# A change to a kernel

A Trainium2 kernel in Tile for eight cores. Each change is traced through the code before it is run; then its result is given, and at the end why.

## The inputs

From the reference program:

~~~python
D_MODEL = 1024
BATCH = 1
SEQ = 256
DEPTH = 2
GRID_W = 64
CTX_LEN = 256
ROPE_BASE = 10000.0
ROPE_DIM = 64
ROPE_FREQS = ROPE_DIM // 4
NORM_EPS = 1e-6
MASK_VALUE = -1e30
DIFF_HEADS = 4
DIFF_DIM = 64
DIFF_VDIM = 2 * DIFF_DIM
DIFF_QBLOCK = 128
HGRN_HEADS = 4
HGRN_DK = 128
HGRN_DV = 128
HGRN_CHUNK = 64
SWA_Q_HEADS = 8
SWA_KV_HEADS = 2
SWA_GROUP = SWA_Q_HEADS // SWA_KV_HEADS
SWA_DIM = 64
WINDOW = 128
SWA_BLOCK = 128
BRANCH_WIDTH = 512
N_BRANCHES = 3
D_FF = 4 * D_MODEL
SPLIT_SIZES = (DIFF_HEADS * 2 * DIFF_DIM, DIFF_HEADS * 2 * DIFF_DIM, DIFF_HEADS * DIFF_VDIM,
               HGRN_HEADS * HGRN_DK, HGRN_HEADS * HGRN_DK, HGRN_HEADS * HGRN_DK,
               HGRN_HEADS * HGRN_DV, HGRN_HEADS * HGRN_DV,
               SWA_Q_HEADS * SWA_DIM, SWA_KV_HEADS * SWA_DIM, SWA_KV_HEADS * SWA_DIM,
               N_BRANCHES * D_MODEL)
IN_WIDTH = sum(SPLIT_SIZES)
F32 = jnp.float32
kernel_name = "hybrid_diffattn_hgrn2_swa_dit"
def setup_float32(seed: int = 0) -> dict:
    key = jax.random.key(0)
    ks = jax.random.split(key, 17)
    def nrm(k, shape, scale):
        return jax.random.normal(k, shape, F32) * scale
    return {
        "x": nrm(ks[0], (BATCH, SEQ, D_MODEL), 1.0),
        "c": nrm(ks[1], (BATCH, D_MODEL), 1.0),
        "ctx": nrm(ks[2], (BATCH, CTX_LEN, D_MODEL), 1.0),
        "c_ctx": nrm(ks[3], (D_MODEL,), 1.0),
        "w_ada": nrm(ks[4], (DEPTH, D_MODEL, 6 * D_MODEL), 0.5 * D_MODEL ** -0.5),
        "b_ada": nrm(ks[5], (DEPTH, 6 * D_MODEL), 0.01),
        "norm_g": 1.0 + nrm(ks[6], (DEPTH, 4, D_MODEL), 0.02),
        "w_in": nrm(ks[7], (DEPTH, D_MODEL, IN_WIDTH), D_MODEL ** -0.5),
        "diff_lambda": nrm(ks[8], (DEPTH, 4, DIFF_DIM), 0.1),
        "diff_subln": 1.0 + nrm(ks[9], (DEPTH, DIFF_VDIM), 0.02),
        "hgrn_lb": nrm(ks[10], (DEPTH, 2, HGRN_HEADS * HGRN_DK), 0.1),
        "hgrn_norm": 1.0 + nrm(ks[11], (DEPTH, HGRN_DV), 0.02),
        "swa_sink": nrm(ks[12], (DEPTH, SWA_Q_HEADS), 0.5),
        "w_branch": nrm(ks[13], (DEPTH, N_BRANCHES, BRANCH_WIDTH, D_MODEL), BRANCH_WIDTH ** -0.5),
        "w_out": nrm(ks[14], (DEPTH, D_MODEL, D_MODEL), D_MODEL ** -0.5),
        "w_mlp_up": nrm(ks[15], (DEPTH, D_MODEL, D_FF), D_MODEL ** -0.5),
        "w_mlp_down": nrm(ks[16], (DEPTH, D_FF, D_MODEL), D_FF ** -0.5),
    }
def setup_float32(seed=0):
    import zlib
    import numpy as np
    out = dict(_drawn_inputs(seed))
    spreads = {}
    factors = {'norm_g': 3.203,
     'diff_lambda': 4.901,
     'diff_subln': 8.0,
     'hgrn_lb': 8.0,
     'hgrn_norm': 8.0,
     'swa_sink': 8.0}
    for name, (base, spread) in spreads.items():
        noise = np.random.default_rng([zlib.crc32(name.encode()), seed]).standard_normal(out[name].shape)
        drawn = base * np.exp(spread * noise) if base else spread * noise
        out[name] = __import__('jax').numpy.asarray(drawn.astype(out[name].dtype))
    for name, factor in factors.items():
        out[name] = (out[name] * factor).astype(out[name].dtype)
    return out
def setup_inputs():
    return {k: jnp.asarray(v).astype(jnp.bfloat16) for k, v in setup_float32(0).items()}
~~~

## The kernel

This version passes the check below. Parts that the changes do not touch are left out, as marked.

~~~python
import math
import numpy as np
import ml_dtypes
import concourse.bass as bass
import concourse.tile as tile
from concourse import mybir
BF = mybir.dt.bfloat16
F32 = mybir.dt.float32
F16 = mybir.dt.float16
U16 = mybir.dt.uint16
ACT = mybir.ActivationFunctionType
OP = mybir.AluOpType
# ... lines 13 to 17 left out
def _consts():
# ... lines 19 to 40 left out
        same = (s // (2 * m)) == (t // (2 * m))
# ... lines 42 to 46 left out
    same = (s // 4) == (t // 4)
# ... lines 48 to 50 left out
    mats.append(w)
    masks.append((same & (s <= t)).astype(np.float32))
    fwd = np.stack(mats + masks, axis=1)
    bwd = fwd[::-1, :, ::-1]
    cdir = np.stack([fwd, bwd]).reshape(2, P, 14 * P)
    cf = ((idx[:, None] % 32 == idx[None, :] % 32) & (idx[:, None] // 64 == idx[None, :] // 64)).astype(np.float32) / 1024
    fl = np.zeros((2, P, 8), np.float32)
    fl[0, :, 0] = 1.0
    fl[1, :, 1] = 1.0
    for d in range(2):
        fl[d, :, 4:8] = [d, 1 - d, 1 - d, d]
    ind = np.zeros((P, 2, 32), np.float32)
    for b_ in range(2):
        ind[idx, b_, 2 * (idx % 16) + b_] = 1.0
    ind = ind.reshape(P, 64)
# ... lines 66 to 71 stand in the diff
        self.t = 0.0
        self.end = 0.0
        self.pe_end = 0.0
    def op(self, eng, cost):
        ready = self.t if eng == "PE" else max(self.t, self.pe_end)
        start = max(self.free[eng], ready)
        self.free[eng] = start + cost
        end = start + cost + 0.15
        self.end = max(self.end, end)
        if eng == "PE":
            self.pe_end = max(self.pe_end, end)
# ... lines 83 to 89 stand in the diff
        self._e, self._c, self._n = eng, clock, name
    def __getattr__(self, nm):
        f = getattr(self._e, nm)
        def call(*a, **k):
            out = k.get("out", a[0] if a else None)
            if out is not None and hasattr(out, "shape"):
                n = 1
                for d in list(out.shape)[1:]:
                    n *= d
                wide = any(getattr(x, "dtype", None) == F32 for x in list(a) + list(k.values()))
                if self._n == "PE":
                    f32 = getattr(k.get("rhs"), "dtype", None) == F32
                    c = max(n, 56) * 0.0005 * (4 if f32 else 1) * (0.5 if out.shape[0] <= 64 else 1)
                elif self._n == "ACT":
                    c = 0.1 + 0.00083 * n + (0.093 if "accum_out" in k else 0) + (1.3 if nm == "preload_act_table_set" else 0)
                else:
                    c = 0.07 + n * (0.00105 if wide else 0.0005)
                self._c.op(self._n, c)
            return f(*a, **k)
        return call
def kernel(tc, ins, outs):
    nc = tc.nc
    G = nc.gpsimd
    clock = Clock()
    V, S, T = Meter(nc.vector, clock, "DVE"), Meter(nc.scalar, clock, "ACT"), Meter(nc.tensor, clock, "PE")
    cbf_d, cdir_d, cf_d, fl_d, ind_d = [nc.inline_tensor(a, name=n) for a, n in zip(_consts(), ("cbf", "cdir", "cff", "cfl", "cind"))]
    pid = nc.sync.partition_id()
    hd = pid // 2
    dr = pid % 2
# ... lines 119 to 125 stand in the diff
        def bc(a, axis, n):
            a = a.unsqueeze(axis)
            shp = list(a.shape)
            shp[axis] = n
            return a.to_broadcast(shp)
        def dma(out, in_, gate=None):
            r = nc.sync.dma_start(out=out, in_=in_)
            if gate is not None:
                tc.add_manual_dep(r.ins, gate.ins.name, mybir.DependencyInfo(mybir.DependencyClass.Sync, mybir.DependencyReason.DATA), reason="prefetch window")
            return r
        def adma(out, in_):
            return nc.scalar.dma_start(out=out, in_=in_)
        NAT = "natural_log_exp_and_others"
        cb = wp.tile([128, 1280], BF, name="cb")
        prc = wp.tile([16, 128], BF, name="prc")
# ... lines 141 to 161 left out
        def load_win(l, part, w=None, gate=None):
            if w is None:
# ... lines 164 to 173 left out
            for dst, c0, off, n in parts[part]:
                dma(out=dst[:, :, c0:c0 + n], in_=src[:, :, bass.ds(off, n)], gate=gate)
# ... lines 176 to 187 left out
        t1 = ps(BF)
# ... lines 189 to 198 left out
        def ada_cols(ws):
            t = ps()
# ... lines 201 to 207 left out
        def exchange(pairs, **pat):
# ... lines 209 to 214 left out
            clock.free["POOL"] = clock.end = max(clock.free["POOL"], clock.t, clock.end) + 1.6 + nb / 360e3
# ... lines 216 to 219 left out
        def mod_tables(raw, l, ch, n, name):
            sh = wp.tile([128, 8, 2], F32, name=f"sh{name}")
            gs = wp.tile([128, 8, 2], F32, name=f"gs{name}")
            o = l * 48 + ch * 8
            last["mod"] = V.tensor_tensor(out=sh[:], in0=raw[:, 0:8, :], in1=bc(bT[:, o:o + 8], 2, 2), op=OP.add)
            V.tensor_tensor(out=gs[:], in0=raw[:, 8:16, :], in1=bc(bT[:, o + 8:o + 16], 2, 2), op=OP.add)
            g = l * 32 + n * 8
            V.scalar_tensor_tensor(out=gs[:], in0=gs[:], scalar=1.0, in1=bc(gT[:, g:g + 8], 2, 2), op0=OP.add, op1=OP.mult)
            return gs, sh
        mods = {}
        last = {}
# ... lines 231 to 242 left out
        def in_sq(i, eng):
            if eng is S:
# ... lines 245 to 254 left out
        def in_transpose(s):
            tt = []
            for q in range(4):
                t = ps()
# ... lines 259 to 265 left out
        def in_mod(s, tt):
            gs, sh = mods[0, 0]
            for kk in (0, 4, 1, 5, 2, 6, 3, 7):
                src = tt[kk // 2][:, (kk % 2) * 256:(kk % 2) * 256 + 256]
                k = KC[kk]
                if kk >= 4:
                    S.activation(out=h0[s][:, kk, :], in_=src, func=ACT.Identity, scale=gs[:, k, s:s + 1], bias=sh[:, k, s:s + 1])
                else:
                    V.tensor_scalar(out=h0[s][:, kk, :], in0=src, scalar1=gs[:, k, s:s + 1], scalar2=sh[:, k, s:s + 1], op0=OP.mult, op1=OP.add)
# ... lines 275 to 283 left out
        t1 = ps(BF)
# ... lines 285 to 294 left out
        load_win(0, 1, win[0], gate=gate0)
# ... lines 296 to 300 left out
        def load_mlp(l, gate=None):
            up = wp.tile([128, 8, 512], BF, name="up")
            dn = wp.tile([128, 4, 1024], BF, name="dn")
            dma(out=up[:], in_=ins["w_mlp_up"][l, :, bass.ds(pid * 512, 512)].rearrange("(k p) f -> p k f", p=128), gate=gate)
            dma(out=dn[:], in_=ins["w_mlp_down"][l, bass.ds(pid * 512, 512), :].rearrange("(k p) f -> p k f", p=128), gate=gate)
            return up, dn
        def load_merge(l):
            wb = wp.tile([128, 12, 1024], BF, name="wb", tag="wb")
            wo = wp.tile([128, 8, 1024], BF, name="wo", tag="wo")
            def part(js, gate=None):
                for j in js:
                    if j < 3:
                        dma(out=wb[:, 4 * j:4 * j + 4, :], in_=ins["w_branch"][l, j].rearrange("(k p) f -> p k f", p=128), gate=gate)
                    else:
# ... lines 315 to 321 stand in the diff
        for l in range(2):
            dma(out=sink[:, l:l + 1], in_=ins["swa_sink"][l, bass.ds(pid, 1)].partition_broadcast(128))
            dma(out=lbr[:, l, :], in_=ins["hgrn_lb"][l, bass.ds(dr, 1), bass.ds(hd * 128, 128)].rearrange("o f -> (o f)").partition_broadcast(128))
        wad0 = [ap.tile([128, 4, 512], BF, name=f"wad0{q}", tag=f"snd{q}") for q in range(2)]
        wad1 = [ap.tile([128, 4, 512], BF, name=f"wad1{q}", tag=f"hTb{q}") for q in range(2)]
        wad2 = [ap.tile([128, 4, 256], BF, name=f"wad2{q}", tag=f"at{q}") for q in range(2)]
        for w, l, off in ((wad0, 0, pid * 512 + 2048), (wad1, 1, pid * 768)):
            for q in range(2):
                dma(out=w[q][:], in_=ins["w_ada"][l, q * 512:(q + 1) * 512, bass.ds(off, 512)].rearrange("(k p) f -> p k f", p=128))
        for q in range(2):
            dma(out=wad2[q][:], in_=ins["w_ada"][1, q * 512:(q + 1) * 512, bass.ds(pid * 768 + 512, 256)].rearrange("(k p) f -> p k f", p=128))
        for h in range(2):
            for q, nm in enumerate(("ctx", "x")):
                dma(out=xs[q * 64 + h * 32:q * 64 + h * 32 + 32, :], in_=ins[nm][0, bass.ds(pid * 32, 32), h * 512:(h + 1) * 512])
        dma(out=cf[:], in_=cf_d[:, :])
        dma(out=eb[:], in_=ind_d.rearrange("p (b m) -> p b m", b=2))
# ... lines 338 to 347 stand in the diff
        lbd = wp.tile([128, 128], F32, name="lbd")
        lb1 = wp.tile([128, 128], F32, name="lb1")
        olb1 = wp.tile([128, 128], F32, name="olb1")
        ysc = wp.tile([128, 4], F32, name="ysc")
        def scalars():
            V.tensor_copy(out=sinkf[:], in_=sink[:])
            gdone["sink"] = clock.end
            for l in range(2):
                V.tensor_tensor(out=lamp[:, l], in0=lamr[:, l, 0::2, :], in1=lamr[:, l, 1::2, :], op=OP.mult)
            V.tensor_reduce(out=lams[:], in_=lamp[:].rearrange("p l v d -> p (l v) d"), axis=AX.X, op=OP.add)
            S.activation(out=lame[:], in_=lams[:], func=ACT.Exp)
            yield
            for l in range(2):
                li = 0.8 - 0.6 * math.exp(-0.3 * l)
# ... lines 362 to 364 left out
            gdone["sgn"] = clock.end
            yield
        def bounds():
# ... lines 368 to 373 left out
            gdone["lb"] = clock.end
        def readout_scales():
            t = ps(BF)
            T.transpose(out=t[:, 0:68], in_=pr2[:], identity=ident[0:68, 0:68])
            V.tensor_copy(out=gT[:, 64:68], in_=t[:, 64:68])
            for l in range(2):
                li = 0.8 - 0.6 * math.exp(-0.3 * l)
                V.tensor_scalar(out=ysc[:, 2 * l:2 * l + 1], in0=gT[:, 64 + l:65 + l], scalar1=0.5 * (1.0 - li), scalar2=None, op0=OP.mult)
                V.tensor_scalar(out=ysc[:, 2 * l + 1:2 * l + 2], in0=gT[:, 66 + l:67 + l], scalar1=0.25, scalar2=None, op0=OP.mult)
            gdone["ysc"] = clock.end
        xr = ap.tile([128, 512], F32, name="xr")
        ROWS = {(0, 1): slice(0, 128), (0,): slice(0, 64), (1,): slice(64, 128)}
        def stats_of(sg):
            R = ROWS[sg]
            st = kp.tile([128, 4], F32, name=f"st{sg[-1]}")
# ... lines 389 to 391 left out
        def residual(sg, y, g2, st, norm=True):
# ... lines 393 to 401 left out
            t = ps()[R]
            T.matmul(t[:, 0:1], lhsT=pair(R), rhs=st[R, 0:1], start=True, stop=True)
            r = kp.tile([128, 4], F32, name=f"rstd{q}")[R]
            if norm:
# ... lines 406 to 409 left out
                t2 = ps()[R]
# ... lines 411 to 413 left out
            r2 = kp.tile([128, 1], F32, name=f"r2{q}")
# ... lines 415 to 425 left out
        def exchange_h(sg, xb, r2, gs_sh, tag):
            R = ROWS[sg]
            P = 64 * len(sg)
            gs, sh = gs_sh
            dg = kp.tile([128, 128], BF, name=f"dg{sg[0]}")
            V.tensor_scalar(out=dg[R, R], in0=ident[R, R], scalar1=r2[R, :], scalar2=None, op0=OP.mult)
            t = ps()
# ... lines 433 to 442 left out
            def mul(q, e):
                V.tensor_tensor(out=tmp[q][:, 2 * e:2 * e + 2], in0=tv[:, 2 * e:2 * e + 2, sg.index(q)], in1=pj(gs, e, q), op=OP.mult)
            def add(q, e):
                last["h"] = V.tensor_tensor(out=mine[q][:, 2 * e:2 * e + 2], in0=tmp[q][:, 2 * e:2 * e + 2], in1=pj(sh, e, q), op=OP.add)
# ... lines 447 to 455 left out
        def ada_rest():
# ... lines 457 to 460 left out
            last["ada"] = V.tensor_copy(out=m1[:], in_=ada_cols(tiles_of(wad1, 4) + tiles_of(wad2, 2))[:, 0:12])
# ... lines 462 to 470 left out
        def mod_rest(l, n):
# ... lines 472 to 475 left out
            gq = kp.tile([128, 8, ns], F32, name="gq_")
            V.tensor_tensor(out=gq[:], in0=chunk(l, ch)[:, :, sg[0]:2], in1=bc(bT[:, o:o + 8], 2, ns), op=OP.add)
            gb = kp.tile([128, 8, ns, 32], BF, name="gb")
# ... lines 479 to 481 left out
            t = ps()
# ... lines 483 to 498 left out
        gdone = {}
        streams = []
        def spawn(g, prio, delay=0.0):
            streams.append([max(clock.t, clock.end) + delay, prio, g, False])
        def chain(*gens):
            for g in gens:
                yield from g
        def mixer(l, hs, post):
# ... lines 507 to 509 left out
            NQ = 4 - i0
# ... lines 511 to 525 left out
            gs = ap.tile([128, 8, 3, NQ * 16], BF, name="gs", tag="gs")
            gr = ap.tile([128, 8, 3, NQ * 16], BF, name="gr", tag="gr")
# ... lines 528 to 535 left out
            def mark(k):
                done[k] = max(clock.t, clock.end)
            def need(*keys):
                both = lambda: {**gdone, **done}
                while not all(k in both() for k in keys):
                    yield BLOCK
                d = both()
                clock.t = max([clock.t] + [d[k] for k in keys])
            def projT(c0, sg, w=wT, width=128):
                t = ps()
# ... lines 546 to 550 left out
            def z_proj(q):
                t = ps()
# ... lines 553 to 556 left out
            def z_chain(sg):
# ... lines 558 to 573 left out
                for q in sg:
# ... lines 575 to 577 left out
                    else:
                        kr = ap.tile([128, 512], F32, name="kr")
                        S.activation(out=u[:, sl], in_=u[:, sl], func=ACT.Ln, bias=1.0)
                        S.activation(out=kr[:, sl], in_=zf[:, sl], func=ACT.Exp, scale=-1.0)
                        V.tensor_tensor(out=nf[:, sl], in0=L1[:, sl], in1=u[:, sl], op=OP.subtract)
                        V.tensor_tensor(out=v3(kn[:, sl]), in0=v3(kr[:, sl]), in1=bc(olb1[:], 1, 2), op=OP.mult)
                    mark(("z", q))
                yield
            def kn_T(sg):
                t = ps(BF)
                o = sg[0] * 256
                n = len(sg) * 256
                for i in range(n // 128):
                    T.transpose(out=t[:, i * 128:(i + 1) * 128], in_=kn[:, o + i * 128:o + (i + 1) * 128], identity=ident)
                V.tensor_copy(out=kTt[:, o:o + n], in_=t[:, 0:n])
# ... lines 593 to 599 stand in the diff
                return c_
            def hq_proj():
                t = projT(256, qs)
                tq = ap.tile([128, 512], F32, name="tq", tag="kr")
                if full:
                    yield from need(("z", 0), ("z", 1))
                    S.activation(out=tq[:, 0:nq], in_=t[:, 0:nq], func=ACT.Tanh, scale=0.5)
                    V.scalar_tensor_tensor(out=qh[:, 0:nq], in0=tq[:, 0:nq], scalar=1.0, in1=t[:, 0:nq], op0=OP.add, op1=OP.mult)
                else:
                    c_ = sigmoid(t, nq, "q")
                    yield
                    S.activation(out=tq[:, 0:nq], in_=c_[:, 0:nq], func=ACT.Exp, scale=-1.0)
                    V.scalar_tensor_tensor(out=qh[:, 0:nq], in0=tq[:, 0:nq], scalar=2.0, in1=t[:, 0:nq], op0=OP.mult, op1=OP.mult)
                mark("qh")
                yield
            def rotary(raw, c0, sg, scale, key):
# ... lines 616 to 620 left out
                if 1 in sg:
                    lo = o + n - 256
                    t2 = ps()
                    T.matmul(t2[:, 0:256], lhsT=swapm, rhs=raw[:, lo:lo + 256], start=True, stop=True)
                    rs = kp.tile([128, 256], BF, name="rs")
                    rc = kp.tile([128, 256], BF, name="rc")
                    V.tensor_tensor(out=rc[:], in0=raw[:, lo:lo + 256], in1=cosT, op=OP.mult)
                    V.tensor_tensor(out=rs[:], in0=t2[:, 0:256], in1=sinT, op=OP.mult)
                    V.tensor_tensor(out=raw[:, lo:lo + 256], in0=rc[:], in1=rs[:], op=OP.add)
                for q in sg:
                    mark((key, q))
                yield
            def values(sg, which=("hv", "dv", "sv")):
                for c0, w, nm in ((128, 128, "hv"), (256, 128, "dv"), (384, 64, "sv")):
                    t = ps()
                    i_ = [2 * q + e for q in sg for e in range(2)]
                    for kk in range(8):
# ... lines 638 to 648 stand in the diff
                    i = i0 + n_
                    for k in range(8):
                        T.matmul(t[:, n_ * 64:(n_ + 1) * 64], lhsT=hs[i // 2][:, k, i % 2::2], rhs=wN[:, KC[k], 448:512], start=k == 0, stop=k == 7)
                gt_ = ap.tile([128, 256], F32, name="gt_")
                m = nq // 2
                yo = Y[:, :, 320:384]
                f3 = lambda a: a.rearrange("p (i f) -> p i f", f=64)
                if full:
                    S.activation(out=gt_[:, 0:m], in_=t[:, 0:m], func=ACT.Tanh, scale=0.5)
                    V.scalar_tensor_tensor(out=yo, in0=f3(gt_[:, 0:m]), scalar=1.0, in1=f3(t[:, 0:m]), op0=OP.add, op1=OP.mult)
                else:
                    c_ = sigmoid(t, m, "g")
                    yield
                    S.activation(out=gt_[:, 0:m], in_=c_[:, 0:m], func=ACT.Exp, scale=-1.0)
                    V.scalar_tensor_tensor(out=yo, in0=f3(gt_[:, 0:m]), scalar=2.0, in1=f3(t[:, 0:m]), op0=OP.mult, op1=OP.mult)
                mark("g")
                yield
            def m_gate(j):
                t = ps()
                for q in qs:
                    o = (q - qs[0]) * 256
# ... lines 670 to 676 stand in the diff
                    last["proj"] = S.activation(out=go, in_=v4(t[:, 0:nq]), func=ACT.Tanh, scale=0.5)
                else:
# ... lines 679 to 690 stand in the diff
                    merge_w[1][2]((4,), gate=last["proj"])
                mark("sent")
                print("VT sent", l, clock.end)
                yield
            def decay(w):
                t = ps()
                for n_ in range(NQ):
                    i = i0 + n_
                    T.matmul(t[:, n_ * 128:(n_ + 1) * 128], lhsT=nf[:, i * 128:(i + 1) * 128], rhs=cd[:, w, :], start=True, stop=True)
                return t
            def states():
                yield from need(("z", 0), ("z", 1), ("hv", 0), ("hv", 1))
                t = ps()
                T.matmul(t[:], lhsT=cd[:, 1, :], rhs=nf[:], start=True, stop=True)
                tt_ = ps()
# ... lines 706 to 708 left out
                al = kp.tile([128, 4], F32, name="al")
# ... lines 710 to 713 left out
                gk = ps()
# ... lines 715 to 726 left out
                V.tensor_scalar(out=s2[:, 1, :], in0=sg[:, 2, :], scalar1=fw, scalar2=None, op0=OP.mult)
                yield
                V.scalar_tensor_tensor(out=sc[:], in0=sg[:, 1, :], scalar=al[:, 0:1], in1=sc[:], op0=OP.mult, op1=OP.add)
                V.scalar_tensor_tensor(out=St[:, 2, :], in0=sc[:], scalar=al[:, 3:4], in1=s2[:, 0, :], op0=OP.mult, op1=OP.add)
                V.scalar_tensor_tensor(out=St[:, 3, :], in0=sc[:], scalar=al[:, 2:3], in1=s2[:, 1, :], op0=OP.mult, op1=OP.add)
                mark("St")
                yield
            def qdecay():
                yield from need(("z", 1), "qh")
                t = decay(0)
                S.activation(out=qd[:, 0:nq], in_=t[:, 0:nq], func=ACT.Exp)
                yield
                V.tensor_tensor(out=qd[:, 0:nq], in0=qd[:, 0:nq], in1=qh[:, 0:nq], op=OP.mult)
                mark("qd")
                yield
# ... lines 742 to 756 stand in the diff
                g = ps()
                for n_ in range(NQ):
                    sl = slice(n_ * 128, (n_ + 1) * 128)
                    T.matmul(g[:, sl], lhsT=xk[:, sl], rhs=xq[:, sl], start=True, stop=True)
                yield
                V.copy_predicated(out=Am[:, 0:nq].rearrange("p (i f) -> p i f", f=128), mask=bc(cd[:, 8 + lev, :].bitcast(U16), 1, NQ), data=g[:, 0:nq].rearrange("p (i f) -> p i f", f=128))
                mark(("lev", lev))
                yield
            def hgrn_out(q):
                t = ps()
                for e in range(2):
                    n_ = 2 * (q - qs[0]) + e
                    for c in range(2):
                        o0 = ((q - qs[0]) * 2 + c) * 128 + e
                        sl = slice(o0, o0 + 127, 2)
# ... lines 772 to 776 left out
                last["y"] = S.activation(out=Y[:, n_:n_ + 2, 128:256], in_=t[:, 0:256].rearrange("p (i f) -> p i f", f=128), func=ACT.Copy, scale=0.5)
            def attn(n_, m):
# ... lines 779 to 781 left out
                yield from need(("q", i // 2), *[("k", q) for q in ks])
                pr = slice(m * 64, m * 64 + 64)
                t = ps()
# ... lines 785 to 789 left out
                nm = qp.tile([128, 1], F32, name="nm")
                sm = qp.tile([128, 1], F32, name="sm")
                rc = qp.tile([128, 1], F32, name="rc_")
# ... lines 793 to 795 left out
                else:
                    yield from need("sink")
                    mx = qp.tile([128, 1], F32, name="mx")
# ... lines 799 to 801 left out
                pb = qp.tile([128, 512], BF, name="pb")
                S.activation(out=pb[:, 0:nk], in_=t[:, 0:nk], func=ACT.Exp, bias=nm[:], accum_out=sm[:])
                if m == 1:
                    se = qp.tile([128, 1], F32, name="se")
                    S.activation(out=se[:], in_=sinkf[:, l:l + 1], func=ACT.Exp, bias=nm[:])
                yield
                if m == 0:
                    yield from need("sgn")
# ... lines 810 to 814 left out
                tp = ps(BF)
# ... lines 816 to 818 left out
                pT = qp.tile([128, 512], BF, name="pT")
                V.tensor_copy(out=pT[:, 0:nk], in_=tp[:, 0:nk])
                yield from need(*[("dv" if m == 0 else "sv", q) for q in ks])
                yield
                o = ps()
                dv = 128 if m == 0 else 64
                vc = 128 if m == 0 else 256
                for kt in range(nk // 128):
                    T.matmul(o[:, 0:dv], lhsT=pT[:, kt * 128:(kt + 1) * 128], rhs=Vt[:, kt, vc:vc + dv], start=kt == 0, stop=kt == nk // 128 - 1)
                yield
                yc = 0 if m == 0 else 256
                S.activation(out=Y[:, n_, yc:yc + dv], in_=o[:, 0:dv], func=ACT.Copy, scale=rc[:])
                mark(("a", n_, m))
                yield
            def finish():
                yield from need("g", "sent", "St", "qd", *[("lev", v) for v in range(6)], *[("a", n_, m) for n_ in range(NQ) for m in range(2)])
                print("VT fin", l, clock.t)
                for q in reversed(qs):
                    hgrn_out(q)
                alltoall([(Yrt[32 * (q - qs[0]):32 * (q - qs[0]) + 32], Y[:, 2 * (q - qs[0]):2 * (q - qs[0]) + 2, :]) for q in reversed(qs)], "R (S t) b f -> S (t b) R f")
# ... lines 839 to 844 stand in the diff
            def wait_seg(q):
                while q not in hs:
                    yield BLOCK
                clock.t = max(clock.t, hs["t", q])
            if full:
                at0 = lambda t, g, p: streams.append([t, p, g, False])
                at0(13.0, z_chain((0, 1)), 0)
                at0(14.0, hq_proj(), 1)
                at0(14.5, chain(need(("z", 0), ("z", 1)), kn_T((0, 1))), 0)
# ... lines 854 to 860 stand in the diff
                    at0(17.0, chain(*gs_), 1)
                for i in range(4):
                    at0(17.0, chain(*at_[i::4]), 2)
                at0(30.0, finish(), 0)
                return
            on = lambda q, *g: chain(wait_seg(q), *g)
# ... lines 867 to 874 stand in the diff
            spawn(chain(level(1), level(4), qdecay()), 3)
            spawn(chain(level(2), level(5)), 3)
            spawn(states(), 1)
            for g in at_:
                spawn(g, 1)
# ... lines 880 to 885 stand in the diff
            t = ps()
            for b in range(2):
                for h in range(4):
                    o = (b * 4 + h) * nt
                    for c in range(2):
                        T.matmul(t[:, o:o + nt], lhsT=Yr[:, 2 * h + c, b * 128:(b + 1) * 128], rhs=idn, start=c == 0, stop=c == 1)
            t2 = ps()
            for b in range(2):
                for h in range(4):
                    o = (b * 4 + h) * nt
                    for c in range(2):
                        T.matmul(t2[c * 64:(c + 1) * 64, o:o + nt], lhsT=Yr[:, 2 * h + c, 256 + 64 * b:320 + 64 * b], rhs=idn, start=True, stop=True)
            yT = ap.tile([128, 12, nt], BF, name="yT")
            yv = yT[:].rearrange("p k t -> p (k t)")
            got = V.tensor_scalar(out=yv[:, 2 * n4:3 * n4], in0=t2[:, 0:n4], scalar1=0.5, scalar2=None, op0=OP.mult)
            mlp_w[l] = load_mlp(l, gate=got)
            if l == 0:
                win[1] = load_win(1, 0, gate=got)
                load_win(1, 1, win[1], gate=got)
            sq = ap.tile([128, 512], BF, name="msq", tag="kTt")
            ssq = (ps(), ps())
# ... lines 907 to 914 left out
                S.activation(out=rs_[:, hv_[v]], in_=rs_[:, hv_[v]], func=ACT.Exp, scale=-0.5)
            gtmp = ap.tile([128, 256], BF, name="gtmp")
            gv = gr[:].rearrange("p r j t -> p (r j) t")
            mg = {j: ap.tile([128, 512], BF, name=f"mg{j}", tag=("kn", "nhi", "qd")[j]) for j in range(3)}
            def branch(j, c0, c1):
                z = ps()
                for ct in range(c0, c1):
                    for k in range(4):
                        T.matmul(z[:, ct * nt:(ct + 1) * nt], lhsT=wb[:, 4 * j + k, ct * 128:(ct + 1) * 128], rhs=yT[:, 4 * j + k, :], start=k == 0, stop=k == 3)
                return z
            def gated(j, z, c0, c1):
                a = dict(scalar=1.0, op0=OP.add) if l == 0 else dict(scalar=2.0, op0=OP.mult)
                c3 = lambda v: v.rearrange("p (c t) -> p c t", t=nt)
                V.scalar_tensor_tensor(out=c3(mg[j][:, c0 * nt:c1 * nt]), in0=gv[:, 8 * j + c0:8 * j + c1, :], in1=c3(z[:, c0 * nt:c1 * nt]), op1=OP.mult, **a)
# ... lines 929 to 937 stand in the diff
            V.scalar_tensor_tensor(out=yv[:, n4:2 * n4], in0=t[:, n4:2 * n4], scalar=ysc[:, 2 * l + 1:2 * l + 2], in1=gtmp[:, 0:n4], op0=OP.mult, op1=OP.mult)
            gated(2, z2, 0, 8)
            yield
            z0 = branch(0, 0, 8)
            gated(0, z0, 0, 8)
            acc(0, 2, 0, 8)
            yield
            y = ps()
            zs = [branch(1, 0, 4), branch(1, 4, 8)]
            for v, z in enumerate(zs):
                gated(1, z, 4 * v, 4 * v + 4)
                acc(1, 0, 4 * v, 4 * v + 4)
                for k in range(4 * v, 4 * v + 4):
                    for si, q in enumerate(sg):
                        for h in range(2):
                            r0 = q * 64 + h * 32
                            T.matmul(y[r0:r0 + 32, :], lhsT=mg[1][:, k * nt + si * 32:k * nt + si * 32 + 32], rhs=wo[:, k, h * 512:(h + 1) * 512], start=k == 0, stop=k == 7)
            yield y
        def mlp(l, q, h):
            up, dn = mlp_w[l]
            at = ap.tile([128, 4, 256], BF, name=f"at{q}")
            tu = [ps() for _ in range(2)]
            for kk in range(8):
# ... lines 961 to 967 stand in the diff
                V.tensor_tensor(out=at[:, 2 * e:2 * e + 2].rearrange("p f t -> p (f t)"), in0=rl[:], in1=rl[:], op=OP.mult)
# ... lines 969 to 974 stand in the diff
                    for f in range(4):
                        T.matmul(t[:], lhsT=at[:, f, b::2], rhs=dn[:, f, h_ * 512:(h_ + 1) * 512], start=f == 0, stop=f == 3)
                    if b == 0:
# ... lines 978 to 985 stand in the diff
            for h_ in range(2):
                for b in range(2):
                    r0 = q * 64 + h_ * 32
                    T.matmul(y[r0:r0 + 32, :], lhsT=eb[:, b, :], rhs=rec[:, h_, b, :], start=b == 0, stop=b == 1)
# ... lines 990 to 998 stand in the diff
            if l == 0:
                G.tensor_copy(out=xr[:], in_=xs[:])
            st = stats_of(sg)
            o = []
            yield from run(merge(l, sg, Yr, gr), o)
            while (l, 0) not in G2 or (l, 1) not in mods:
                yield BLOCK
            yield from run(residual(sg, o[-1], G2[l, 0], st), o)
            xb, r2, update = o[-1]
            h = exchange_h(sg, xb, r2, mods[l, 1], "hTb")
# ... lines 1009 to 1014 stand in the diff
            yield
        def post2(l, q, h, st):
            o = []
            yield from run(mlp(l, q, h), o, stop=True)
            while (l, 1) not in G2:
                yield BLOCK
            if l == 0:
                while (1, 0) not in mods or "lb" not in gdone:
                    yield BLOCK
# ... lines 1024 to 1031 stand in the diff
                else:
                    merge_w[1] = load_merge(1)
                    merge_w[1][2]((2, 0, 1, 3), gate=last["h"])
            else:
                yield from run(residual((q,), o[-1], G2[l, 1], st, norm=False), o)
                xb = o[-1][0]
                fin = wp.tile([64, 8, 512], BF, name="fin", tag="wT")
                gather([(fin[h_ * 32:h_ * 32 + 32], xb[64 + h_ * 32:64 + h_ * 32 + 32, :]) for h_ in range(2)])
                for h_, e in ((0, nc.sync), (1, nc.scalar)):
                    e.dma_start(out=outs[0][0, :, h_ * 512:(h_ + 1) * 512].rearrange("(r t) f -> t r f", t=32), in_=fin[h_ * 32:h_ * 32 + 32, :, :])
            yield
        def aux():
            readout_scales()
            yield
# ... lines 1046 to 1051 stand in the diff
            bounds()
            yield
            yield from mod_rest(1, 0)
            mod_cols(1, 2)
            yield from mod_rest(1, 2)
        clock.free.update(PE=13.0, ACT=14.0, DVE=14.0, POOL=10.0)
        mixer(0, {0: h0[0][:], 1: h0[1][:]}, post)
        while streams:
            runnable = [e for e in streams if not e[3]]
            assert runnable
            now = clock.free["PE"]
            e = min(runnable, key=lambda e: (max(e[0], now), e[1], e[0]))
            clock.t = e[0]
            try:
                e[3] = clock.step(e[2]) is BLOCK
                e[0] = clock.t
# ... lines 1068 to 1071 left out
            if not e[3] or ended:
                for o in streams:
                    if o is not e:
                        o[3] = False
~~~

## The check

Each version is built for the chip and then run in the instruction-level simulator with its race detector on. The run must end, and the outputs must be finite and agree with the reference within bounds. A version can fail by a data race, a semaphore race, a deadlock, NaN or inf, wrong values, a read of memory that it has not written, or a refusal by the build. The simulator fills memory that was never written with NaN and refuses most reads of bytes that still belong to an earlier tile. Tile gives a tile its slot at its first write; tiles of one tag take their slots in the order in which the code first writes them, while other ready work may be reordered; a deadlock over slots is found when the kernel is built.

## Change 1, to the kernel above

~~~diff
--- before.py
+++ after.py
@@ -66,6 +66,7 @@
     b = lambda a: np.ascontiguousarray(a).astype(ml_dtypes.bfloat16)
     return b(cbf), np.ascontiguousarray(cdir).astype(np.float16), np.ascontiguousarray(cf), np.ascontiguousarray(fl), b(ind)
 BLOCK = object()
+NOWAIT = object()
 class Clock:
     def __init__(self):
         self.free = {"PE": 0.0, "ACT": 0.0, "DVE": 0.0, "POOL": 0.0}
@@ -83,7 +84,8 @@
     def step(self, g):
         self.end, self.pe_end = self.t, 0.0
         v = next(g)
-        self.t = max(self.t, self.end)
+        if v is not NOWAIT:
+            self.t = max(self.t, self.end)
         return v
 class Meter:
     def __init__(self, eng, clock, name):
@@ -119,7 +121,7 @@
     kvh = pid // 4
     pool = tc.alloc_tile_pool(name="main", bufs=1) if False else None
     with tc.sbuf_pool(name="w", bufs=1) as wp, tc.sbuf_pool(name="a", bufs=1) as ap, \
-            tc.sbuf_pool(name="wk", bufs=2) as kp, tc.sbuf_pool(name="wq", bufs=4) as qp, tc.psum_pool(name="ps", bufs=8) as pp, \
+            tc.sbuf_pool(name="wk", bufs=2) as kp, tc.sbuf_pool(name="wq", bufs=4) as qp, tc.sbuf_pool(name="we", bufs=3) as ep, tc.psum_pool(name="ps", bufs=8) as pp, \
             tc.manual_schedule(engines={mybir.EngineType.PE, mybir.EngineType.Activation, mybir.EngineType.DVE, mybir.EngineType.SP}):
         def ps(dt=F32):
             return pp.tile([128, 512], F32, name="ps", tag="b") if dt == F32 else pp.tile([128, 1024], BF, name="psb", tag="b")
@@ -315,7 +317,7 @@
                         q = j - 3
                         dma(out=wo[:, 4 * q:4 * q + 4, :], in_=ins["w_out"][l, q * 512:(q + 1) * 512].rearrange("(k p) f -> p k f", p=128), gate=gate)
             return wb, wo, part
-        lamr = ap.tile([128, 2, 4, 64], BF, name="lamr", tag="gs")
+        lamr = ap.tile([128, 2, 4, 64], BF, name="lamr", tag="jk0")
         dma(out=lamr[:].rearrange("p l v d -> p (l v d)"), in_=ins["diff_lambda"].rearrange("l v d -> (l v d)").partition_broadcast(128))
         sink = wp.tile([128, 2], BF, name="sink")
         lbr = wp.tile([128, 2, 128], BF, name="lbr")
@@ -338,10 +340,10 @@
         dma(out=pr2[64:66, :], in_=ins["diff_subln"][:, :])
         dma(out=pr2[66:68, :], in_=ins["hgrn_norm"][:, :])
         merge_w = {0: load_merge(0)}
-        merge_w[0][2]((2,))
+        merge_w[0][2]((2, 0, 1))
         mlp_w = {}
         sinkf = wp.tile([128, 2], F32, name="sinkf")
-        lamp = ap.tile([128, 2, 2, 64], F32, name="lamp", tag="gr")
+        lamp = ap.tile([128, 2, 2, 64], F32, name="lamp", tag="jk1")
         lams = wp.tile([128, 4], F32, name="lams")
         lame = wp.tile([128, 4], F32, name="lame")
         sgn = wp.tile([128, 2], F32, name="sgn")
@@ -593,7 +595,7 @@
                 mark("kT")
                 yield
             def sigmoid(t, n, nm):
-                c_ = kp.tile([128, 256], F32, name="sgc")
+                c_ = ep.tile([128, 256], F32, name="sgc")
                 V.tensor_scalar(out=c_[:, 0:n], in0=t[:, 0:n], scalar1=-80.0, scalar2=None, op0=OP.max)
                 S.activation(out=c_[:, 0:n], in_=c_[:, 0:n], func=ACT.Exp, scale=-1.0)
                 S.activation(out=c_[:, 0:n], in_=c_[:, 0:n], func=ACT.Ln, bias=1.0)
@@ -638,11 +640,11 @@
                         for n_, i in enumerate(i_):
                             T.matmul(t[:, n_ * w:(n_ + 1) * w], lhsT=hs[i // 2][:, kk, (i % 2) * 128:(i % 2) * 128 + 128], rhs=wN[:, KC[kk], c0:c0 + w], start=kk == 0 and n_ == 0, stop=kk == 7 and i == i_[-1])
                         if kk == 3:
-                            yield
+                            yield NOWAIT
                     S.activation(out=Vt[:, i_[0]:i_[-1] + 1, c0 - 128:c0 - 128 + w], in_=t[:, 0:len(i_) * w].rearrange("p (i f) -> p i f", f=w), func=ACT.Copy)
                     for q in sg:
                         mark((nm, q))
-                    yield
+                    yield NOWAIT
             def g_gate():
                 t = ps()
                 for n_ in range(NQ):
@@ -670,7 +672,7 @@
                     for k in range(8):
                         T.matmul(t[:, o:o + 256], lhsT=wT[:, KC[k], 384 + 128 * j:512 + 128 * j], rhs=hs[q][:, k, :], start=k == 0, stop=k == 7)
                     if q == 0:
-                        yield
+                        yield NOWAIT
                 go = gs[:, :, j, :].rearrange("p s (i t) -> p i s t", t=32)
                 v4 = lambda a: a.rearrange("p (i s t) -> p i s t", s=8, t=32)
                 if full:
@@ -679,12 +681,14 @@
                     c_ = sigmoid(t, nq, "m")
                     yield
                     last["proj"] = S.activation(out=go, in_=v4(c_[:, 0:nq]), func=ACT.Exp, scale=-1.0)
-                yield
+                mark(("m", j))
+                yield NOWAIT
             def m_send():
+                yield from need(("m", 0), ("m", 1), ("m", 2))
                 alltoall([(gr[:].rearrange("p r j t -> p r (j t)"), gs[:].rearrange("p s j t -> p (s j t)"))], "R p (S f) -> S p R f")
                 if full:
                     yield from ada_rest()
-                    merge_w[0][2]((0, 1, 3, 4), gate=last["ada"])
+                    merge_w[0][2]((3, 4), gate=last["ada"])
                 else:
                     while 1 not in merge_w:
                         yield BLOCK
@@ -742,15 +746,15 @@
             def level(lev):
                 yield from need(("z", 1), "qh", "kT")
                 t = decay(2 + lev)
-                e = kp.tile([128, 512], BF, name="e")
+                e = ep.tile([128, 512], BF, name="e")
                 S.activation(out=e[:, 0:nq], in_=t[:, 0:nq], func=ACT.Exp)
                 e2 = e
                 if lev == 5:
                     e2 = ap.tile([128, 512], BF, name="e2")
                     S.activation(out=e2[:, 0:nq], in_=t[:, 0:nq], func=ACT.Exp, scale=-1.0)
                 yield
-                xq = kp.tile([128, 512], BF, name="xq")
-                xk = kp.tile([128, 512], BF, name="xk")
+                xq = ep.tile([128, 512], BF, name="xq")
+                xk = ep.tile([128, 512], BF, name="xk")
                 V.tensor_tensor(out=xq[:, 0:nq], in0=e[:, 0:nq], in1=qh[:, 0:nq], op=OP.mult)
                 V.tensor_tensor(out=xk[:, 0:nq], in0=e2[:, 0:nq], in1=kq, op=OP.mult)
                 yield
@@ -839,6 +843,7 @@
                 spawn(post(l, qs, Yrt, gr), 0)
                 if full:
                     spawn(aux(), 1)
+                    spawn(aux2(), 4, 24.0)
                     S.preload_act_table_set(NAT)
                 yield
             at_ = [attn(n_, m) for n_ in reversed(range(NQ)) for m in range(2)]
@@ -854,7 +859,7 @@
                 at0(15.0, rotary(rawk, 128, (0, 1), 1.0, "k"), 1)
                 at0(16.0, rotary(rawq, 0, (0, 1), 0.125, "q"), 1)
                 at0(19.0, values((0, 1)), 3)
-                at0(23.0, chain(m_gate(0), m_gate(1), m_gate(2), m_send()), 2)
+                at0(23.0, chain(m_gate(0), m_gate(1), m_gate(2), m_send()), 1)
                 at0(24.0, g_gate(), 3)
                 at0(23.0, scalars(), 3)
                 for i, gs_ in enumerate(((level(0), level(3)), (states(), level(1), level(4)), (level(2), level(5), qdecay()))):
@@ -867,8 +872,8 @@
             spawn(on(1, z_chain((1,)), kn_T((1,))), 0)
             spawn(on(1, hq_proj()), 1)
             spawn(on(1, rotary(rawk, 128, (1,), 1.0, "k"), rotary(rawq, 0, (1,), 0.125, "q"), values((1,))), 2)
-            spawn(on(1, m_gate(0), m_gate(1), m_gate(2), m_send()), 5)
-            spawn(on(1, g_gate()), 6)
+            spawn(on(1, m_gate(0), m_gate(1), m_gate(2), m_send()), 2)
+            spawn(on(1, g_gate()), 3)
             spawn(on(0, z_chain((0,))), 0)
             spawn(on(0, rotary(rawk, 128, (0,), 1.0, "k"), values((0,))), 0)
             spawn(chain(level(0), level(3)), 3)
@@ -880,6 +885,8 @@
             spawn(finish(), 0)
         def merge(l, sg, Yr, gr):
             wb, wo, _ = merge_w[l]
+            while "ysc" not in gdone:
+                yield BLOCK
             nt = 32 * len(sg)
             idn = ident[0:nt, 0:nt]
             n4 = 4 * nt
@@ -929,9 +936,6 @@
             def acc(a, b_, c0, c1):
                 sl = slice(c0 * nt, c1 * nt)
                 V.tensor_tensor(out=mg[a][:, sl], in0=mg[a][:, sl], in1=mg[b_][:, sl], op=OP.add)
-            yield
-            while "ysc" not in gdone:
-                yield BLOCK
             z2 = branch(2, 0, 8)
             V.scalar_tensor_tensor(out=yv[:, 0:n4], in0=t[:, 0:n4], scalar=ysc[:, 2 * l:2 * l + 1], in1=rs_[:, 0:n4], op0=OP.mult, op1=OP.mult)
             V.tensor_tensor(out=gtmp[:, 0:n4], in0=rs_[:, n4:2 * n4], in1=t2[:, n4:2 * n4], op=OP.mult)
@@ -961,7 +965,7 @@
                 for f in range(4):
                     T.matmul(tu[f // 2][:, (f % 2) * 256:(f % 2) * 256 + 256], lhsT=up[:, KC[kk], f * 128:(f + 1) * 128], rhs=h[:, kk, :], start=kk == 0 and f % 2 == 0, stop=kk == 7 and f % 2 == 1)
                 if kk == 3:
-                    yield
+                    yield NOWAIT
             for e in range(2):
                 rl = kp.tile([128, 512], BF, name="rl")
                 S.activation(out=rl[:], in_=tu[e][:], func=ACT.Relu)
@@ -969,6 +973,7 @@
             yield
             rec = ap.tile([128, 2, 2, 512], BF, name=f"rec{q}", tag=f"hTa{q}")
             snd = ap.tile([128, 2, 2, 512], BF, name=f"snd{q}", tag=f"snd{q}")
+            te = 0.0
             for h_ in range(2):
                 for b in range(2):
                     t = ps()
@@ -978,8 +983,10 @@
                         V.tensor_copy(out=snd[:, h_, b, :], in_=t[:])
                     else:
                         last["snd"] = S.activation(out=snd[:, h_, b, :], in_=t[:], func=ACT.Copy)
+                    te = max(te, clock.end)
                     if not (h_ == 1 and b == 1):
-                        yield
+                        yield NOWAIT
+            clock.t = te
             alltoall([(rec[:, h_], snd[:, h_]) for h_ in range(2)], "R (S t) b f -> S (R t) b f")
             yield
             y = ps()
@@ -990,9 +997,9 @@
             yield y
         def run(g, out, stop=False):
             for v in g:
-                if v is not None and v is not BLOCK:
+                if v is not None and v is not BLOCK and v is not NOWAIT:
                     out.append(v)
-                yield v if v is BLOCK else None
+                yield v if v is BLOCK or v is NOWAIT else None
         h1 = {}
         flags = set()
         def post(l, sg, Yr, gr):
@@ -1009,6 +1016,7 @@
             if l == 0:
                 load_win(1, 2, win[1], gate=last["h"])
                 load_win(1, 3, win[1], gate=last["h"])
+            print("VT h", l, clock.end)
             update()
             for q in reversed(sg):
                 spawn(post2(l, q, h[q], stats_of((q,))), 0 if q == 1 else 1, 0.0 if q == 1 else 2.0)
@@ -1024,8 +1032,8 @@
                 yield from run(residual((q,), o[-1], G2[l, 1], st), o)
                 xb, r2, update = o[-1]
                 h1.update(exchange_h((q,), xb, r2, mods[1, 0], "hTa"))
-                h1["t", q] = clock.end
                 print("VT h1", q, clock.end)
+                h1["t", q] = clock.end + (3.0 if q == 0 else 0.0)
                 if q == 1:
                     update()
                     mixer(1, h1, post)
@@ -1046,6 +1054,7 @@
             yield from mod_rest(0, 0)
             mod_cols(0, 2)
             yield
+        def aux2():
             yield from mod_rest(0, 2)
             mod_cols(1, 0)
             yield
~~~

### Trace

1. Hunks in order.
 - `NOWAIT = object()`, and `Clock.step` keeps `self.t` on NOWAIT. Build-time estimate only.
 - Pool `ep`, `bufs=3`.
 - `lamr` moves from tag `gs` to `jk0`, `lamp` from `gr` to `jk1`.
 - `wb` parts 0 and 1 load with part 2, with no gate; `m_send` at depth 0 then loads only `(3, 4)`.
 - `sgc`, `e`, `xq`, `xk` move from `kp` (2 slots) to `ep` (3 slots).
 - `values`, `m_gate` and `mlp` yield NOWAIT; `m_gate` marks `("m", j)`; `m_send` needs all three marks.
 - `finish` spawns `aux2()` at priority 4 with delay 24.0; the tail of `aux` becomes `aux2`.
 - Priorities of `m_gate` and `g_gate` rise.
 - `merge` waits for `ysc` at its start, not before `z2`.
 - `mlp` keeps `te`; `run` passes NOWAIT; a print is added; `h1["t", 0]` gains 3.0.

2. NOWAIT through the Python layers. `chain` uses `yield from`, so the token reaches `clock.step`, which returns it; `is BLOCK` is then false and `e[0] = clock.t` keeps the old time. In `run`, would NOWAIT be appended to `out` and taken for the `y` tile by `o[-1]`? The filter `v is not BLOCK and v is not NOWAIT` excludes it, and the next line forwards it. `mlp` is driven through `run(mlp(l, q, h), o, stop=True)`, so only `y` lands in `o`.

3. Names. `aux2` is defined after `aux` in `kernel`, before `mixer(0, ...)` and the stream loop; `finish` refers to it only when stepped. `("m", j)` is put in `done` by `mark`, in the same mixer as `m_send`. `chain(m_gate(0), m_gate(1), m_gate(2), m_send())` runs them in sequence, so all three keys exist when `need` is met; it returns without BLOCK and lifts `clock.t`. `te` starts at 0.0 and gets `clock.end` four times, so `clock.t = te` is a proper time.

4. `lamr` and `lamp`. `m_gate` at 23.0 now has priority 1 while `scalars()` at 23.0 has 3. With the old tags the first ACT write of `gs` could be placed ahead of the DVE reads of `lamr`, which the new tags avoid. Who writes the bytes of `lamr`? The `dma(out=lamr[:]...)` right after the tile call covers all 512 elements, 1024 bytes. `lamp` is written for l = 0 and 1 by `V.tensor_tensor(out=lamp[:, l], ...)` before `tensor_reduce`. Both operands stay in SBUF with the same shapes.

5. Could the `jk0` slot deadlock SP? The printed code shows no other `jk0` or `jk1`; lines that may use them are left out. If earlier input work owns the slot, its readers precede `lamr` in the code and depend on loads queued earlier on SP, so the DMA waits forward only. A later owner would wait for the reads in `scalars`, and `attn` with m = 0 needs `sgn`, so those reads are placed before `finish`. No cycle follows from the printed lines.

6. Ungated `wb`. The old call already wrote part 2 with no gate, which took the whole slot. Now j = 2, 0, 1 write rows 8:12, 0:4, 4:8: all 12 rows once. `m_send` writes `wo` rows 0:4 and 4:8. Every piece read by `branch` and the `wo` matmuls is loaded exactly once. At depth 1, `m_send` may reach its wait much earlier at priority 2; `while 1 not in merge_w: yield BLOCK` holds it until `post2` for q = 0 has built the pair. The `(4,)` write then follows j = 3, and `last["proj"]` was set by `m_gate`.

7. `sgc` at depth 1. Streams that can hold one across a yield: `hq_proj`, the `m_gate` chain (one at a time) and `g_gate`: three. Two slots would let a third DVE write wait on an ACT read that is placed later; `ep` has three. Within a chain, `m_gate(1)` reuses the slot only after the Exp of `m_gate(0)` has been issued. That fits.

8. `e`, `xq`, `xk`. In both mixers the levels sit in three chains: (0,3), (1,4), (2,5). Each chain holds at most one of each tile, across the yields before the multiplies and before the `g` matmuls. First trip: three first writes take three slots; level 3 writes `e` after level 0's last reader has been issued. Last trip, level 5, has `e2` in its own tag. Three slots match three chains.

9. Space. `ep` adds 4 tags × 3 × 1024 = 12288 bytes, and `kp` loses 4 × 2 × 1024 = 8192: net 4096. If `jk0` and `jk1` were new tags in `ap`, 2048 more. `gs` and `gr` hold 8·3·64·2 = 3072 bytes in their own right, so they do not shrink. The total cannot be formed from the printed lines.

10. PSUM slots, 8 of tag `b`. A deadlock needs eight tiles whose last reader or remaining matmuls lie behind a ninth tile's first write on PE. `values` and depth-0 `m_gate` hold one half-filled tile each across the middle yield. With NOWAIT the stream keeps its early `e[0]`, so it is more likely to be chosen again at once, and such tiles are held for less time. `hq_proj` and `g_gate` hold one each at depth 1, but their readers take no further PE result directly. `mlp` for two q holds 2 + 2 `tu`, later one `y` each. `aux2` can now interleave there with one `t` in `mod_rest`. Two pairs of `tu` plus a few single tiles stays below eight unless left-out lines hold several more.

11. `merge` and `ysc`. `post` enters `merge` after the copy to `xr` and blocks until `ysc`. Who sets it? `aux`, whose first act is `readout_scales()`, spawned in the same step of `finish`. It waits for nothing that `merge` makes, so `runnable` is never empty for this reason. With the wait moved up, `t` and `t2` are no longer held across it; the first DVE read of `ysc` still follows its writes. At depth 1 the key already exists.

12. `aux2` moved. Depth-0 `post` needs `G2[0, 0]` and `mods[0, 1]`: `mod_rest(0, 0)` and `mod_cols(0, 2)` remain in `aux`. `post2` needs `G2[0, 1]`, `mods[1, 0]` and `lb`: `mod_rest(0, 2)`, `mod_cols(1, 0)` and `bounds()` in `aux2`, behind explicit BLOCK loops. Depth 1's `G2[1, 0]`, `mods[1, 1]` and `G2[1, 1]` are guarded likewise. While both `post2` streams wait they hold two `y` banks, leaving six for `aux2`. It can be picked since blocked streams are skipped. `mixer(1, ...)` starts only after `lb`, so `olb1` is written before `z_chain` reads it.

13. Order of collectives. The depth-1 `m_send` exchange may now stand before the q = 0 `mlp` or `h1` exchange. It depends on `h1[1]` and depth-0 `gr` readers, and those readers are all issued in `merge`. All eight cores get one program, so the order agrees between them. The 3.0 added to `h1["t", 0]` only delays the q = 0 streams in the estimate; `hs["t", q]` is set in the same step as `hs[q]`.

14. Weighing. No new operand reads unwritten bytes, every moved wait has a producer outside its own dependency chain, and slot counts match the concurrent streams. The riskiest new access is the early write of `gs` against `lamr`, closed by `tag="jk0"`; next is the late `aux2`, closed by the BLOCK loops in `post2`. Residual doubt: PSUM slot deadlock from the new interleaving, and an unseen space total. The forecast is a pass.

Verdict before the run: it passes the check (chance of passing: 80 in 100).

### Result

The version passed the check.

## Why change 1 passed

A near version deadlocked:

~~~text
concourse.bass_interp.DeadlockException: Deadlock detected!
Tile e_2202 (needed by I-2203, InstActivation from kernel.py::110) is waiting for a slot of tag 'e' (without tag= or offset=, a tile's tag is its name) of pool 'wk' (bufs=2); all of that tag's slots are held by e_1960, e_2172.
If the tiles on a line above must be live at the same time, raise bufs= for their tag or give some of them another tag.
Core 0, ins I-2204, InstActivation from kernel.py::110 deadlocked waiting for instruction I-2203, InstActivation from kernel.py::110 to start in instruction I-2204
[cut]
~~~

From that version to this one:

~~~diff
--- before.py
+++ after.py
@@ -122,5 +122,5 @@
     pool = tc.alloc_tile_pool(name="main", bufs=1) if False else None
     with tc.sbuf_pool(name="w", bufs=1) as wp, tc.sbuf_pool(name="a", bufs=1) as ap, \
-            tc.sbuf_pool(name="wk", bufs=2) as kp, tc.sbuf_pool(name="wq", bufs=4) as qp, tc.psum_pool(name="ps", bufs=8) as pp, \
+            tc.sbuf_pool(name="wk", bufs=2) as kp, tc.sbuf_pool(name="wq", bufs=4) as qp, tc.sbuf_pool(name="we", bufs=3) as ep, tc.psum_pool(name="ps", bufs=8) as pp, \
             tc.manual_schedule(engines={mybir.EngineType.PE, mybir.EngineType.Activation, mybir.EngineType.DVE, mybir.EngineType.SP}):
         def ps(dt=F32):
@@ -596,5 +596,5 @@
                 yield
             def sigmoid(t, n, nm):
-                c_ = kp.tile([128, 256], F32, name="sgc")
+                c_ = ep.tile([128, 256], F32, name="sgc")
                 V.tensor_scalar(out=c_[:, 0:n], in0=t[:, 0:n], scalar1=-80.0, scalar2=None, op0=OP.max)
                 S.activation(out=c_[:, 0:n], in_=c_[:, 0:n], func=ACT.Exp, scale=-1.0)
@@ -747,5 +747,5 @@
                 yield from need(("z", 1), "qh", "kT")
                 t = decay(2 + lev)
-                e = kp.tile([128, 512], BF, name="e")
+                e = ep.tile([128, 512], BF, name="e")
                 S.activation(out=e[:, 0:nq], in_=t[:, 0:nq], func=ACT.Exp)
                 e2 = e
@@ -754,6 +754,6 @@
                     S.activation(out=e2[:, 0:nq], in_=t[:, 0:nq], func=ACT.Exp, scale=-1.0)
                 yield
-                xq = kp.tile([128, 512], BF, name="xq")
-                xk = kp.tile([128, 512], BF, name="xk")
+                xq = ep.tile([128, 512], BF, name="xq")
+                xk = ep.tile([128, 512], BF, name="xk")
                 V.tensor_tensor(out=xq[:, 0:nq], in0=e[:, 0:nq], in1=qh[:, 0:nq], op=OP.mult)
                 V.tensor_tensor(out=xk[:, 0:nq], in0=e2[:, 0:nq], in1=kq, op=OP.mult)
~~~

The place most exposed is the slot count of tag `e` in `level`. Each `level` writes `e` on ACT, yields, and only in a later step issues `V.tensor_tensor(out=xq[:, 0:nq], in0=e[:, 0:nq], ...)`, which reads it. Three streams run levels: (0,3), (1,4) and (2,5). Each can stand at that yield with one `e` unread, so three can be live together.

The near version kept `e` in `kp`, pool `wk`, with `bufs=2`. Its build stopped with `e_2202` waiting for a slot held by `e_1960` and `e_2172`: a third `e` was written in code order before a holder was released. ACT is under `manual_schedule`, so I-2204 stands behind I-2203; likely a holder's release lies behind that blocked work, though the message does not print the whole cycle.

This version takes `e` from `ep`, `bufs=3`. A chain starts its second level only after the first has issued all its readers, so three slots cover three chains. `xq`, `xk` and `sgc` got the same third slot; no message shows that they needed it.

In the kernel before the change two slots passed with the same three chains. The order in which its stream loop picked them did not end in this deadlock. Change 1 alters that order, among other ways through the NOWAIT yields, the new priorities and the later `aux2`; no run shows which of these brought the third `e` forward.

On a chip. No chip run of this version is shown, and a pass in the simulator leaves that open.

The trace in hindsight. The forecast was right. Step 8 decided it: "Three slots match three chains", with each chain holding at most one tile of each tag. Step 7 made the same count for `sgc`. The result settles the open doubts of steps 5, 9 and 10 for this build: no cycle over `jk0`, space sufficed, and the PSUM slots of tag `b` did not deadlock. Steps 5, 9 and 10 rested on left-out lines. The closing step named the early write of `gs` against `lamr` as the riskiest access and put PSUM slots among the residual doubts; the near run places the sharper risk in step 8.

To carry over. When a change alters the order in which generator streams are stepped, count for each tag how many written tiles the streams can hold across a yield with a read or write still to come, and compare that with the pool's `bufs`.
